# A change to a kernel

A Trainium2 kernel in Tile. Each change is traced through the code before it is run; then its result is given, and at the end why.

## The inputs

From the reference program:

~~~python
D_MODEL = 1024
BATCH = 1
SEQ = 256
DEPTH = 4
N_MIXERS = 3
N_MEM = 256
GRID_W = 64
HEAD_DIM = 64
ROPE_THETA = 10000.0
LN_EPS = 1e-5
RMS_EPS = 1e-6
MASK_VALUE = -1e30
FNET_GROUPS = 4
GQA_Q_HEADS = D_MODEL // HEAD_DIM
GQA_KV_HEADS = GQA_Q_HEADS // 4
Q_BLOCK = 128
DIL_PAIRS = ((128, 1), (512, 4), (2048, 16))
DIL_GROUPS = len(DIL_PAIRS)
DIL_HEADS = D_MODEL // HEAD_DIM
DIL_WIDTH = DIL_GROUPS * DIL_HEADS * HEAD_DIM
MEM_HEADS = 4
MEM_WIDTH = MEM_HEADS * HEAD_DIM
BRANCH_WIDTH = D_MODEL
INNER = BRANCH_WIDTH + MEM_WIDTH
TAIL = INNER + MEM_WIDTH
COLS_A = TAIL
COLS_B = GQA_Q_HEADS * HEAD_DIM + 2 * GQA_KV_HEADS * HEAD_DIM + TAIL
COLS_C = 3 * DIL_WIDTH + TAIL
N_LAYERS_A = (DEPTH + 2) // 3
N_LAYERS_B = (DEPTH + 1) // 3
N_LAYERS_C = DEPTH // 3
DEEPNORM_ALPHA = (2.0 * DEPTH) ** 0.25
DEEPNORM_BETA = (8.0 * DEPTH) ** -0.25
DEPTH_2 = 2
CHUNK = 128
D_MIX = D_MODEL
GMLP_HEADS = 4
GMLP_HEAD_DIM = 64
GMLP_W = GMLP_HEADS * GMLP_HEAD_DIM
SSD_HEADS = 6
def setup_inputs(seed=0):
    out = dict(first_inputs(seed))
    for name, value in second_inputs(seed + 1).items():
        if name != "x":
            out[name + "_2"] = value
    return out
def setup_inputs(seed=0):
    import zlib
    import numpy as np
    out = dict(_drawn_inputs(seed))
    spreads = {}
    factors = {'mem': 2.999,
     'w_mem_kv': 2.778,
     'q_norm_g': 8.0,
     'k_norm_g': 8.0,
     'gmlp_v_norm_g_2': 21.351,
     'gmlp_b_s_2': 8.0,
     'ssd_conv_b_2': 2.865,
     'ssd_norm_g_2': 4.023,
     'mla_q_norm_g_2': 8.0,
     'mla_kv_norm_g_2': 8.0,
     'final_norm_g_2': 22.465,
     'norm_mlp_g_2': 2.864}
    for name, (base, spread) in spreads.items():
        noise = np.random.default_rng([zlib.crc32(name.encode()), seed]).standard_normal(out[name].shape)
        drawn = base * np.exp(spread * noise) if base else spread * noise
        out[name] = __import__('jax').numpy.asarray(drawn.astype(out[name].dtype))
    for name, factor in factors.items():
        out[name] = (out[name] * factor).astype(out[name].dtype)
    return out
~~~

## The kernel

This version passes the check below. Parts that the changes do not touch are left out, as marked.

~~~python
import math
from contextlib import ExitStack
import concourse.bass as bass
import concourse.tile as tile
from concourse import mybir
from concourse.masks import make_identity
from concourse._compat import with_exitstack
F32 = mybir.dt.float32
F32R = mybir.dt.float32r
BF16 = mybir.dt.bfloat16
AF = mybir.ActivationFunctionType
ALU = mybir.AluOpType
AX = mybir.AxisListType
PSUM = bass.MemoryType.PSUM
P = 128
T = 256
D = 1024
PC = 1024
DEPTH = 4
ALPHA = (2.0 * DEPTH) ** 0.25
LN_EPS = 1e-5
RMS_EPS = 1e-6
GELU_C = 0.044715
GELU_S = math.sqrt(2.0 / math.pi)
# ... lines 25 to 36 left out
        for key, n in LAYER2:
# ... lines 38 to 46 left out
ORDER = ((0, 1, 2, 3, 8, 9, 4, 5, 6, 7), (0, 1, 2, 3, 8, 9, 4, 5, 6, 7), (8, 9, 0, 1, 2, 3, 4, 5, 6, 7))
END_ORDER = ((4, 0, 8), (3, 2, 6), (4, 4, 4), (3, 2, 6), (3, 4, 4), (3, 4, 4))
P_ORDER = (0, 1, 5, 6, 7, 2, 3, 4)
WIDTH = dict(memT=1024, wmem=1024, dftc=516, dftt=768, a=1024, b=1024, c=1024, o=1024, cq=844, ckv=1024,
             qb=576, kvb=768, xs=768, bc=1024, uv=1024, z=768, ws=512, p=1024, m1=1024, m2=1024)
def width(key):
    return WIDTH[key] if key in WIDTH else WIDTH[key[:-1]]
def used(key):
    return 512 if key.startswith("dftt") else width(key)
@with_exitstack
def kernel_body(ctx: ExitStack, tc: tile.TileContext, x_in, wall, vec, tabs, small, out, dbg=None):
    nc = tc.nc
    V, A, G, PE = nc.vector, nc.scalar, nc.gpsimd, nc.tensor
    pool = lambda name, bufs, **kw: ctx.enter_context(tc.tile_pool(name=name, bufs=bufs, **kw))
    cst = pool("cst", 1)
    scratch = pool("dram", 1, space=bass.MemoryType.DRAM).tile([T, D], F32, name="scratch")
    wp = pool("wp", 1)
    ab = pool("ab", 1)
    psum = pool("psum", 1, space=PSUM)
    def acc(shape):
        return psum.tile(shape, F32, tag="acc", name="acc", bufs=3)
    def scp(shape):
        return psum.tile(shape, F32, tag="sc", name="sc", bufs=2)
    def tpp(shape):
        return psum.tile(shape, F32, tag="tp", name="tp", bufs=2)
    def pvp(shape):
        return psum.tile(shape, F32, tag="pv", name="pv", bufs=1)
    def st(n, dt=F32):
        return ab.tile([P, n], dt, tag=f"st{n}", name=f"st{n}", bufs=8)
    def pt(shape, dt=F32):
        return ab.tile(shape, dt, tag="P", name="pt", bufs=4)
    def dump(name, ap, idx=None):
        if dbg is not None and name in dbg:
            d = dbg[name] if idx is None else dbg[name][idx]
            nc.sync.dma_start(d, ap)
# ... lines 82 to 85 left out
    NRAW, NW, AHEAD, HOLD = 4, 12, 2, 2
    def load_raw(n):
        key, _ = order[n]
        w = used(key)
        t = wp.tile([P, PC], F32, tag="raw", name="raw", bufs=NRAW)
        ins = nc.sync.dma_start(t[:, :w], wall[n][:, :w]).ins
        if key.startswith("ws"):
            G.affine_select(
                out=t[:, :w].rearrange("p (h t) -> p h t", h=4), in_=t[:, :w].rearrange("p (h t) -> p h t", h=4),
                pattern=[[0, 4], [1, P]], compare_op=ALU.is_ge, fill=0.0, base=0, channel_multiplier=-1)
        raws[n] = t
        return ins
    class Halves:
        def __init__(self, tiles, cut):
            self.tiles, self.cut = tiles, cut
        def __getitem__(self, at):
            p, c = at
            i = c.start // self.cut
            return self.tiles[i][p, c.start - i * self.cut:c.stop - i * self.cut]
    splits, late = [], dict(after=None, skip=0, n=0)
    def tail_of_chain():
        late["skip"] -= 1
        if late["skip"] < 0 and late["n"] > 0:
            late["n"] -= 1
            return tc.issue_after(late["after"])
        return ExitStack()
    def split_w(n):
        key, _ = order[n]
# ... lines 114 to 116 left out
        for c in (slice(0, cut), slice(cut, w)):
            k = c.stop - c.start
            h = wp.tile([P, PC // 2], F32R, tag="wh", name="wh", bufs=NW)
            l = wp.tile([P, PC // 2], F32R, tag="wl", name="wl", bufs=NW)
# ... lines 121 to 124 left out
            if len(splits) > HOLD:
                for i, before in zip((ih, il), splits[-1 - HOLD]):
                    tc.add_manual_dep(i, before.name, mybir.DependencyInfo(
# ... lines 128 to 132 left out
    def behind():
        return tc.issue_after(urgent[0]) if urgent[0] is not None else ExitStack()
    def W(key, i, ahead=AHEAD):
        n = where[(key, i)]
        while state["split"] <= min(n + ahead, len(order) - 1):
            while state["raw"] <= min(state["split"] + 1, len(order) - 1):
                load_raw(state["raw"])
                state["raw"] += 1
            split_w(state["split"])
            state["split"] += 1
        return wts[n]
    def split(h, l, src, scale=None, eng=None):
        if scale is None:
            A.copy(out=h, in_=src)
            return (eng or V).tensor_tensor(out=l, in0=src, in1=h.bitcast(F32), op=ALU.subtract).ins
        else:
            A.activation(out=h, in_=src, func=AF.Copy, scale=scale)
            return (eng or V).scalar_tensor_tensor(
                out=l, in0=src, scalar=scale, in1=h.bitcast(F32), op0=ALU.mult, op1=ALU.subtract).ins
    def pool_sub(out, a, b):
        G.tensor_tensor(out=out, in0=a, in1=b, op=ALU.subtract)
    def pool_add(out, a, b):
        G.tensor_tensor(out=out, in0=a, in1=b, op=ALU.add)
    done = [None]
    class Group:
        def __init__(self, out, n, bank=None):
            self.out, self.bank = out, bank if bank is not None else {}
            self.bank["n"] = self.bank.get("n", 0) + 3 * n
        def add(self, a, b):
            (ah, al), (bh, bl) = a, b
            bk = self.bank
            for s, m in ((ah, bh), (ah, bl), (al, bh)):
                i = bk["i"] = bk.get("i", 0) + 1
                done[0] = PE.matmul(out=self.out, lhsT=s, rhs=m, start=(i == 1), stop=(i == bk["n"]), skip_group_check=True).ins
    sc_read = []
    def add_pairs(pairs):
        last, before = None, sc_read[-2:]
        for ga, a0, b0, gb_, a1, b1 in pairs:
            for n in range(3):
                for gr, (ah, al), (bh, bl) in ((gb_, a1, b1), (ga, a0, b0)):
                    s, m = ((ah, bh), (ah, bl), (al, bh))[n]
                    bk = gr.bank
                    i = bk["i"] = bk.get("i", 0) + 1
                    with (tc.high_priority() if True else ExitStack()):
                        with (tc.issue_after(last) if last is not None else ExitStack()):
                            last = PE.matmul(out=gr.out, lhsT=s, rhs=m, start=(i == 1), stop=(i == bk["n"]), skip_group_check=True).ins
                    for r in before:
                        tc.add_manual_dep(last, r.name, mybir.DependencyInfo(
                            mybir.DependencyClass.Sync, mybir.DependencyReason.DATA))
                    before = []
    def hl(pair, f):
        return f(pair[0]), f(pair[1])
    END = object()
    def run(steps):
        while True:
            try:
                next(steps)
            except StopIteration as e:
                return e.value
    def weave(fill, pairs, per, depth):
        pairs, live, more = list(pairs), [], True
        while more or pairs or live:
            for _ in range(per):
                more = more and next(fill, END) is not END
            live = [g for g in live if next(g, END) is not END]
            if pairs and len(live) < depth and pairs[0][0]():
                g = pairs.pop(0)[1]()
                next(g)
                live.append(g)
    ident = cst.tile([P, P], F32, name="ident")
    make_identity(nc, ident)
    mhalf = cst.tile([P, 12], F32, name="mhalf")
    G.memset(mhalf, -0.5)
    x = cst.tile([P, 2, D], F32, name="x")
    xTh = cst.tile([P, 8, T], F32R, name="xTh")
    xTl = cst.tile([P, 8, T], F32R, name="xTl")
    for n in range(4):
        load_raw(n)
    nc.sync.dma_start(x[:, 0, :], x_in[0:P, :])
    with tc.issue_after(load_raw(4)):
        nc.sync.dma_start(x[:, 1, :], x_in[P:2 * P, :])
    state["raw"] = 5
    def bcast(dst, off, n):
        nc.sync.dma_start(dst, vec[off:off + n].partition_broadcast(P))
    normed = [None]
    def rsqrt(src, n, mul, eps, res=None):
        o = res if res is not None else st(n)
        v = st(n)
        G.tensor_scalar(out=v, in0=src, scalar1=mul, scalar2=eps, op0=ALU.mult, op1=ALU.add)
        G.tensor_tensor(out=o, in0=v, in1=mhalf[:, 0:n], op=ALU.pow)
        return o
    def transpose_x(hf, blk, src, order_):
        tp = scp([P, 4, P])
        for j in range(4):
            PE.transpose(tp[:, j, :], src[:, j * P:(j + 1) * P], ident)
        k = slice(4 * blk, 4 * blk + 4)
        if order_ == "seq":
            for j in range(4):
                f = lambda t: t[:, 4 * blk + j, hf * P:(hf + 1) * P].rearrange("p (a b c) -> p a b c", a=8, b=4, c=4)
                r = split(f(xTh), f(xTl), tp[:, j, :].rearrange("p (c b a) -> p a b c", a=8, b=4, c=4))
        else:
            c = slice(hf, T, 2) if order_ == "class" else slice(hf * P, (hf + 1) * P)
            r = split(xTh[:, k, c], xTl[:, k, c], tp)
        sc_read.append(r)
    def mm_out(dst, key, ys, npieces, by_class=False, ready=lambda i: True, n_end=0):
        gr, last = {}, npieces - 4
        keep, skip, n_late = END_ORDER[n_end]
        for hf in range(2):
            for blk in range(2):
                gr[hf, blk] = Group((tpp if hf + blk == 2 else acc)([P, 512]), npieces)
        def go(i, hf, blks=(0, 1)):
            w = W(key, i, AHEAD if i < last else 0)
            for blk in blks:
                gr[hf, blk].add(hl(ys(i), lambda t: t[:, hf::2] if by_class else t[:, hf * P:(hf + 1) * P]),
                                hl(w, lambda t: t[:, blk * 512:(blk + 1) * 512]))
        for i in range(last):
            while not ready(i):
                yield
            go(i, 0)
            go(i, 1)
            yield
        while not all(ready(i) for i in range(last, npieces)):
            yield
        for hf in range(2):
            for blk in range(2):
                for i in range(last, npieces):
                    with (tc.issue_after(first) if hf and i >= npieces - keep else ExitStack()):
                        go(i, hf, (blk,))
                mid = done[0]
                with behind():
                    dst(hf, blk, gr[hf, blk].out)
            if hf == 0:
                first = mid
                urgent[0] = normed[0]
                W(key, npieces - 1)
            else:
                late.update(after=normed[0], skip=skip, n=n_late)
            yield
        urgent[0] = None
    ssx = {}
    def square(hf, b):
        if b == 0:
            ssx[hf] = st(2)
        j = pt([P, 512])
        A.activation(out=j, in_=x[:, hf, b * 512:(b + 1) * 512], func=AF.Square, scale=1.0 / 32,
                     accum_out=ssx[hf][:, b:b + 1])
    def rms_x(hf):
        v, r = st(1), st(1)
        G.tensor_scalar(out=v, in0=ssx[hf][:, 0:1], scalar1=ssx[hf][:, 1:2], scalar2=RMS_EPS, op0=ALU.add, op1=ALU.add)
        G.tensor_tensor(out=r, in0=v, in1=mhalf[:, 0:1], op=ALU.pow)
        return r
    def norm_x(hf, g):
        r = rms_x(hf)
        for b in range(2):
            c = slice(b * 512, (b + 1) * 512)
            t = pt([P, 512])
            normed[0] = V.scalar_tensor_tensor(out=t, in0=x[:, hf, c], scalar=r, in1=g[:, c], op0=ALU.mult, op1=ALU.mult).ins
            transpose_x(hf, b, t, None)
    def load_gn(off):
        t = ab.tile([P, D], F32, tag="gn", name="gn", bufs=1)
        bcast(t, off, D)
        return t
    gn = [None]
    zero = cst.tile([P, 512], BF16, name="zero")
    G.memset(zero, 0.0)
    def keep_warm(n):
        t = scp([P, 512])
        for i in range(n):
            PE.matmul(out=t, lhsT=zero[:, 0:P], rhs=zero, start=(i == 0), stop=(i == n - 1))
    p1 = ExitStack()
    pool1 = p1.enter_context(tc.tile_pool(name="p1", bufs=1))
    def ph(shape, dt=F32R):
        return pool1.tile(shape, dt, tag="ph", name="ph", bufs=20)
    sg = pool1.tile([P, 10, T], F32, name="sg")
    mkT = [pool1.tile([P, 2, T], F32R, name=f"mkT{i}") for i in range(2)]
    mv = [pool1.tile([P, 2, T], F32R, name=f"mv{i}") for i in range(2)]
    rtab = pool1.tile([P, 2, 4, 64], F32, name="rtab")
    mask = pool1.tile([P, 2, 512], BF16, name="mask")
    def load_gb(i):
        ts = [ph([P, 512], F32) for _ in range(4)]
        for n, t in enumerate(ts):
            bcast(t, 2048 * i + 512 * n, 512)
        return ts
    bn = {}
    def stats(hf, b):
        if b == 0:
            bn[hf] = ab.tile([P, 2, 6], F32, tag="bn", name="bn", bufs=2)
        V.bn_stats(out=bn[hf][:, b, :], in_=x[:, hf, b * 512:(b + 1) * 512])
    def layer_norm(hf, gb, order_=None):
        s6 = bn[hf]
        ms = st(2)
# ... lines 324 to 358 left out
    for hf in range(2):
# ... lines 360 to 362 left out
    dump("h0", x)
    def proj_N(key, blk, hf_major=False, rows_=None):
        ps = [acc([P, 512]) for _ in range(2)]
        gr = [Group(ps[hf], 8) for hf in range(2)]
        rows_ = rows_ or (lambda t, k, hf: t[:, k, hf * P:(hf + 1) * P])
        def go(i, hf):
            w = W(key, 4 * blk + i)
            for kk in range(2):
                k = 2 * i + kk
                gr[hf].add((rows_(xTh, k, hf), rows_(xTl, k, hf)), hl(w, lambda t: t[:, kk * 512:(kk + 1) * 512]))
        for n, (i, hf) in enumerate([(i, hf) for hf in range(2) for i in range(4)] if hf_major else
                                    [(i, hf) for i in range(4) for hf in range(2)]):
            go(i, hf)
            if n % 2:
                yield
        return ps
    def proj_T(key, blk, alloc=None):
        ps = [(alloc or acc)([P, 2, T]) for _ in range(2)]
# ... lines 381 to 392 left out
    def gate(ps, c0):
        th = ab.tile([P, 2, T], F32, tag="th", name="th", bufs=2)
# ... lines 395 to 409 left out
    def pt_tiles():
        return (ab.tile([P, 512], F32R, tag="PTh", name="PTh", bufs=3),
                ab.tile([P, 512], F32R, tag="PTl", name="PTl", bufs=3))
    def transpose_bank(srcs):
        tp = tpp([P, 512])
        n = 0
        for off, s in srcs:
            PE.transpose(tp[:, off:off + P], s, ident)
            n = max(n, off + P)
        h, l = pt_tiles()
        split(h[:, :n], l[:, :n], tp[:, :n])
        return h, l
    ys = {}
    def finish_y(c):
        t = ph([P, 2, T])
        A.copy(out=t[:, 0, :], in_=sg[:, c, :])
        pool_sub(t[:, 1, :], sg[:, c, :], t[:, 0, :].bitcast(F32))
        ys[c] = t
    def finish(pv, c):
        for e in range(2):
            r = slice(64 * e, 64 * e + 64)
            if c in has_gate:
                V.scalar_tensor_tensor(out=sg[r, c, :], in0=pv[r, e, :], scalar=0.5, in1=sg[r, c, :],
                                       op0=ALU.mult, op1=ALU.mult)
            else:
                A.copy(out=sg[r, c, :], in_=pv[r, e, :])
        (has_y if c in has_gate else has_branch).add(c)
    def pair_dense(q, k, v, bias_scale, c):
# ... lines 438 to 465 left out
        finish(pv, c)
    def memory_pair(qm, i):
        rows = lambda e: slice(64 * e, 64 * e + 64)
        return pair_dense(lambda e, hf: hl(qm, lambda t: t[rows(e), i, hf * P:(hf + 1) * P]),
                          lambda e: hl(mkT, lambda t: t[rows(e), i, :]),
                          lambda kc: hl(mv, lambda t: t[:, kc, i * P:(i + 1) * P]), None, 8 + i)
    def tail(key, blk0, by_class=False):
        half = lambda hf: slice(hf, T, 2) if by_class else slice(hf * P, (hf + 1) * P)
        ps = yield from proj_N(key, blk0, True, lambda t, k, hf: t[:, k, half(hf)])
        qm = (ph([P, 2, T]), ph([P, 2, T]))
        for hf in range(2):
            t = pool1.tile([P, 512], F32, tag="tq", name="tq", bufs=2)
            th = pool1.tile([P, 256], F32, tag="tqh", name="tqh", bufs=2)
            with tc.high_priority():
                A.activation(out=t[:, 0:256], in_=ps[hf][:, 0:256], func=AF.Copy, scale=0.125)
                A.activation(out=th, in_=ps[hf][:, 256:512], func=AF.Tanh, scale=0.5)
                V.scalar_tensor_tensor(out=t[:, 256:512], in0=th, scalar=1.0, in1=ps[hf][:, 256:512], op0=ALU.add, op1=ALU.mult)
            tp = tpp([P, 4, P])
            for j in range(4):
                PE.transpose(tp[:, j, :], t[:, j * P:(j + 1) * P], ident)
            split(qm[0][:, :, half(hf)], qm[1][:, :, half(hf)], tp[:, 0:2, :])
            A.copy(out=sg[:, 8:10, half(hf)], in_=tp[:, 2:4, :])
        has_gate.update((8, 9))
        return qm
    def gates(key, blk):
        for b in range(2):
            ps = yield from proj_T(key, blk + b)
            for j in range(2):
                gate(ps[j], 4 * b + 2 * j)
    def out_and_norm(i, order_, next_order=None):
        gb = []
        def add(hf, blk, ps):
            c = slice(blk * 512, (blk + 1) * 512)
            with tc.high_priority():
                V.scalar_tensor_tensor(out=x[:, hf, c], in0=x[:, hf, c], scalar=ALPHA, in1=ps, op0=ALU.mult, op1=ALU.add)
                stats(hf, blk)
                if blk == 1:
                    layer_norm(hf, gb, next_order)
        def ready(n):
            if order_[n] not in has_y:
                return False
            if n == 5 and not gb:
                gb.extend(load_gb(i + 1))
                if next_order == "rms":
                    gn[0] = load_gn(10496)
            for c in order_[n:n + 3]:
                if c in has_y and c not in ys:
                    finish_y(c)
            return True
        ys.clear()
        yield from mm_out(add, f"o{i}", lambda n: (ys[order_[n]][:, 0, :], ys[order_[n]][:, 1, :]), 10, i == 2, ready, i)
        for t in (has_gate, has_branch, has_y):
            t.clear()
        dump(f"h{i + 1}", x)
    def layer_fourier(i):
        j = i // 3
        key = f"a{j}"
        dc = W(f"dftc{j}", 0)
        dt_ = [W(f"dftt{j}", n) for n in range(2)]
        uv = []
        mid = ph([P, 2, 2, P])
        G.memset(mid.bitcast(F32), 0.0)
        for g in range(4):
            uh, ul = ph([P, 2, 258]), ph([P, 2, 258])
            for hf in range(2):
                tp = tpp([P, 258])
                gr = Group(tp, 2)
                for kc in range(2):
                    k = 2 * g + kc
                    gr.add((xTh[:, k, hf * P:(hf + 1) * P], xTl[:, k, hf * P:(hf + 1) * P]),
                           hl(dc, lambda t: t[:, kc * 258:(kc + 1) * 258]))
                split(uh[:, hf, :], ul[:, hf, :], tp)
            for n, t in enumerate((uh, ul)):
                G.tensor_copy(out=mid[:, n, :, 32 * g:32 * g + 1], in_=t[:, :, 128:129])
            uv.append((uh, ul))
        qm = run(tail(key, 0))
        odd = [pool1.tile([P, 2, T], F32, tag="odd", name="odd", bufs=2) for _ in range(2)]
        def positions(g):
            sp = scp([P, 2, T])
            bk = {}
            for part in range(2):
# ... lines 547 to 553 left out
            o = odd[g // 2][:, g % 2, :]
            sc_read.append(V.tensor_tensor(out=o, in0=sp[:, 0, :], in1=r, op=ALU.subtract).ins)
            G.dma_start(sg[0:127, 2 * g + 1, :], o[1:128])
        def middle():
            sp = scp([P, T])
            gr = Group(sp, 2)
            for kc in range(2):
                gr.add(hl((mid[:, 0], mid[:, 1]), lambda t: t[:, kc, :]), hl(dt_[kc], lambda t: t[:, 0:T]))
            r = pt([P, T])
            sc_read.append(A.copy(out=r, in_=sp).ins)
            G.dma_start(sg[127:128, 1:8:2, :], r[0:128:32, :])
            has_branch.update(range(8))
        def fill():
            for g in range(4):
                positions(g)
                yield
            middle()
            yield from gates(key, 1)
            yield from out_and_norm(i, ORDER[0], "rms" if i == DEPTH - 1 else None)
        weave(fill(), [(lambda: True, lambda m=m: memory_pair(qm, m)) for m in range(2)], 2, 2)
    def rope(ps, n, cos, sin, w, eng=None):
        t1 = ab.tile([P, 512], F32, tag="t1", name="t1", bufs=2)
        t2 = ab.tile([P, 512], F32, tag="t2", name="t2", bufs=2)
        v = lambda t: t[:, :n * 64].rearrange("p (n d) -> p n d", d=64)
        b = lambda t: t.unsqueeze(1).to_broadcast([P, n, 64])
        src = ps.rearrange("p (n d) -> p n d", d=64)
        with tc.high_priority():
            V.tensor_tensor(out=v(t1), in0=src, in1=b(cos), op=ALU.mult)
            V.tensor_tensor(out=v(t2), in0=src, in1=b(sin), op=ALU.mult)
        four = lambda t: t[:, :n * 64].rearrange("p (n t w) -> p n t w", t=2, w=w)
        for s in range(2):
            pool_add(four(t1)[:, :, s, :], four(t1)[:, :, s, :], four(t2)[:, :, 1 - s, :])
        return t1
    def sum_squares(ps, n, dst):
        sq = pt([P, n, 64])
        with tc.high_priority():
            A.activation(out=sq, in_=ps.rearrange("p (n d) -> p n d", d=64), func=AF.Square)
        V.tensor_reduce(out=dst, in_=sq, axis=AX.X, op=ALU.add)
    def layer_gqa(i):
        key = "b"
        tab, gqk = ph([P, 2, 4, 64], F32), ph([P, 4, 64], F32)
        bcast(gqk.rearrange("p a d -> p (a d)"), 10240, 256)
        for hf in range(2):
            for s in range(2):
                V.tensor_tensor(out=tab[:, hf, 2 * s, :], in0=rtab[:, hf, 0, :], in1=gqk[:, s, :], op=ALU.mult)
                V.tensor_tensor(out=tab[:, hf, 2 * s + 1, :], in0=rtab[:, hf, 1, :], in1=gqk[:, s, :], op=ALU.mult)
        ps = run(proj_N(key, 0, True))
        kT = [[ph([P, 2, T]) for _ in range(2)] for _ in range(2)]
        vd = [[ph([P, 4, 2, 64]) for _ in range(2)] for _ in range(2)]
        for hf in range(2):
            ss = st(4)
# ... lines 605 to 615 left out
            for n in range(4):
                PE.transpose(tp[:, n, :], kd[:, n].rearrange("p e d -> p (e d)"), ident)
            for n in range(2):
                c = slice(hf * P, (hf + 1) * P)
                split(kT[n][0][:, :, c], kT[n][1][:, :, c], tp[:, 2 * n:2 * n + 2, :])
        qT = {}
        qs = pool1.tile([P, 16, 2], F32, name="qs")
        rows = lambda e: slice(64 * e, 64 * e + 64)
        def queries(b):
            ps = yield from proj_N(key, 1 + b)
            for n in range(2):
                qT[2 * b + n] = (ph([P, 2, T]), ph([P, 2, T]))
            for hf in range(2):
                ss = st(8)
# ... lines 630 to 634 left out
                for n in range(4):
                    PE.transpose(tp[:, n, :], rq[:, n * P:(n + 1) * P], ident)
                c = slice(hf * P, (hf + 1) * P)
                for n in range(2):
                    t = qT[2 * b + n]
                    split(t[0][:, :, c], t[1][:, :, c], tp[:, 2 * n:2 * n + 2, :])
        def pair(c):
            kv = c // 2
            return pair_dense(
                lambda e, hf: hl(qT[c // 2], lambda t: t[rows(e), c % 2, hf * P:(hf + 1) * P]),
                lambda e: hl(kT[kv // 2], lambda t: t[rows(e), kv % 2, :]),
                lambda kc: hl(vd[kc], lambda t: t[:, kv].rearrange("p e d -> p (e d)")),
                lambda e: qs[:, 2 * c + e, :], c)
        ready = set()
        def fill():
            for b in range(2):
                yield from queries(b)
            ready.update(range(8))
            qm.append((yield from tail(key, 3)))
            ready.update((8, 9))
            yield from gates(key, 4)
            yield from out_and_norm(i, ORDER[1], "class")
        qm = []
        weave(fill(), [(lambda c=c: c in ready, lambda c=c: pair(c) if c < 8 else memory_pair(qm[0], c - 8))
                       for c in ORDER[1]], 1, 3)
    def pair_dilated(qk, v, c):
        rows = lambda e: slice(64 * e, 64 * e + 64)
        pr = {}
        for hf in range(2):
            hc = slice(hf * P, (hf + 1) * P)
            sc, bk = [scp([P, 512]) for _ in range(2)], [{}, {}]
            gs = [[Group(sc[e][:, 0:T] if g == 0 else sc[e][:, P + g * P:2 * P + g * P], 1, bk[e]) for g in range(3)]
                  for e in range(2)]
            todo = []
            for g in (2, 1, 0):
                kc = slice(0, T) if g == 0 else hc
                a, b = [(hl(qk[g], lambda t: t[rows(e), 0, hc]), hl(qk[g], lambda t: t[rows(e), 1, kc])) for e in range(2)]
                todo.append((gs[0][g], *a, gs[1][g], *b))
            add_pairs(todo)
            for e in range(2):
                p = pt([P, 512])
                nm, sm, r = st(1), st(1), st(1)
                sc_read.append(V.tensor_tensor_reduce(out=p, in0=sc[e], in1=mask[:, hf, :], scale=-0.125, scalar=3.0e38,
                                                      op0=ALU.add, op1=ALU.min, accum_out=nm).ins)
                A.activation(out=p, in_=p, func=AF.Exp, bias=nm, scale=-1.0, accum_out=sm)
# ... lines 680 to 689 left out
        for kc in range(2):
            for s, m in ((0, 0), (0, 1), (1, 0)):
                PE.matmul(out=pv, lhsT=v[0][:, s, kc, :], rhs=pts[kc][m], start=(n == 0), stop=False,
                          skip_group_check=True)
                n += 1
        for g in (1, 2):
            for hf in range(2):
                for s, m in ((0, 0), (0, 1), (1, 0)):
                    n += 1
                    PE.matmul(out=pv[:, :, hf * P:(hf + 1) * P], lhsT=v[g][:, s, hf, :],
                              rhs=pts[1 + g][m][:, hf * T:(hf + 1) * T], start=False, stop=(n == tot),
                              skip_group_check=True)
        finish(pv, c)
    def layer_dilated(i):
        key = "c"
        kinds = []
        for p in range(8):
            kinds += [(p, "q", 0), (p, "k", 0), (p, "q", 1), (p, "k", 1), (p, "q", 2), (p, "k", 2)]
            kinds += [(p, "v", 0), (p, "v", 1), (p, "v", 2)]
        roped, vt, qm = {}, {}, []
        def projections(b):
            ps = yield from proj_N(key, 1 + b)
            cur = kinds[4 * b:4 * b + 4]
            s = 0
            while s < 4:
                e = s
                while e < 4 and (cur[e][1] == "v") == (cur[s][1] == "v") and cur[e][0] == cur[s][0]:
                    e += 1
                for hf in range(2):
                    src = ps[hf][:, s * P:e * P]
                    if cur[s][1] != "v":
                        r = rope(src, 2 * (e - s), rtab[:, hf, 2, :], rtab[:, hf, 3, :], 32)
                        for n in range(s, e):
                            roped[cur[n], hf] = r[:, (n - s) * P:(n - s + 1) * P]
                    else:
                        for n in range(s, e):
                            if cur[n] not in vt:
                                vt[cur[n]] = ph([P, 2, 2, P])
                            t = vt[cur[n]]
                            with tc.high_priority():
                                split(t[:, 0, hf, :], t[:, 1, hf, :], ps[hf][:, n * P:(n + 1) * P])
                s = e
            for p in range(8):
                for g in range(3):
                    kk = [(p, "q", g), (p, "k", g)]
                    if all((a, 0) in roped for a in kk):
                        tp = scp([P, 2, T])
                        for s, a in enumerate(kk):
                            for hf in range(2):
                                PE.transpose(tp[:, s, hf * P:(hf + 1) * P], roped.pop((a, hf)), ident)
                        t = (ph([P, 2, T]), ph([P, 2, T]))
                        sc_read.append(split(t[0], t[1], tp))
                        vt[p, "qk", g] = t
        def fill():
            qm.append((yield from tail(key, 0, True)))
            for b in range(18):
                yield from projections(b)
            yield from gates(key, 19)
            yield from out_and_norm(i, ORDER[2], "seq")
        def ready(c):
            return bool(qm) if c >= 8 else (c, "v", 2) in vt
        def pair(c):
            if c >= 8:
                return memory_pair(qm[0], c - 8)
            return pair_dilated([vt.pop((c, "qk", g)) for g in range(3)], [vt.pop((c, "v", g)) for g in range(3)], c)
        weave(fill(), [(lambda c=c: ready(c), lambda c=c: pair(c)) for c in ORDER[2]], 2, 3)
        for hf in range(2):
            for c in range(4):
                nc.gpsimd.dma_start(
                    scratch[hf * P:(hf + 1) * P, :].rearrange("(a b c) d -> c b a d", a=8, b=4, c=4)[c],
                    x[32 * c:32 * c + 32, hf, :])
        for hf in range(2):
            nc.gpsimd.dma_start(x[:, hf, :], scratch[hf * P:(hf + 1) * P, :])
    layer_fourier(0)
    nc.scalar.dma_start(rtab, tabs[:, 0:512].rearrange("p (h k d) -> p h k d", h=2, k=4))
    for hf in range(2):
# ... lines 766 to 771 left out
    p1.close()
    sc_read.clear()
    p2 = ctx.enter_context(tc.tile_pool(name="p2", bufs=1))
    def ph2(shape, dt=F32R):
        return p2.tile(shape, dt, tag="ph2", name="ph2", bufs=12)
    r2 = p2.tile([P, 2, 2, 32], F32, name="r2")
    nc.scalar.dma_start(r2, tabs[:, 1536:1664].rearrange("p (h k d) -> p h k d", h=2, k=2))
    cmask = p2.tile([P, T], F32, name="cmask")
    nc.scalar.dma_start(cmask, tabs[:, 1664:1920])
    tri = p2.tile([P, P], F32, name="tri")
# ... lines 782 to 784 left out
    identb = p2.tile([P, P], BF16, name="identb")
    smaskb = p2.tile([P, P], BF16, name="smaskb")
    A.copy(out=identb, in_=ident)
    A.copy(out=smaskb, in_=smask)
    def load_g(off, n, tag, bufs=1):
        t = p2.tile([P, n], F32, tag=tag, name=tag, bufs=bufs)
        bcast(t, off, n)
        return t
    def proj2_N(key, n, kper, hf_major=False):
        ps = [acc([P, n]) for _ in range(2)]
        gr = [Group(ps[hf], 8) for hf in range(2)]
        m = 8 // kper
        for i, hf in [(i, hf) for hf in range(2) for i in range(m)] if hf_major else [(i, hf) for i in range(m) for hf in range(2)]:
            w = W(key, i)
            for kk in range(kper):
                k = kper * i + kk
                gr[hf].add((xTh[:, k, hf * P:(hf + 1) * P], xTl[:, k, hf * P:(hf + 1) * P]),
                           hl(w, lambda t: t[:, kk * n:(kk + 1) * n]))
            if hf:
                yield
        return ps
    def proj2_T(key, n, kper):
        nch = n // P
        banks = [acc([P, 2, T]) for _ in range((nch + 1) // 2)]
        ps = [banks[c // 2][:, c % 2, :] for c in range(nch)]
        bk = [{} for _ in banks]
        gr = [Group(ps[c], 8, bk[c // 2]) for c in range(nch)]
        for i in range(8 // kper):
            w = W(key, i)
            for c in range(nch):
                for kk in range(kper):
                    gr[c].add(hl(w, lambda t: t[:, kk * n + c * P:kk * n + (c + 1) * P]),
                              (xTh[:, kper * i + kk, :], xTl[:, kper * i + kk, :]))
            yield
        return ps
    def rms_rows(src, n, mul, eps):
        j, ss = pt([P, n]), st(1)
        A.activation(out=j, in_=src, func=AF.Square, accum_out=ss)
        return rsqrt(ss, 1, mul, eps)
    def rope32(dst, src, n, hf, r=None):
        t1 = ab.tile([P, n, 2, 16], F32, tag="t1", name="t1", bufs=2)
        t2 = ab.tile([P, n, 2, 16], F32, tag="t2", name="t2", bufs=2)
        f = lambda t: t.rearrange("p n t w -> p n (t w)")
        b = lambda k: r2[:, hf, k, :].unsqueeze(1).to_broadcast([P, n, 32])
        for k, t in enumerate((t1, t2)):
            if r is None:
                V.tensor_tensor(out=f(t), in0=src, in1=b(k), op=ALU.mult)
            else:
                V.scalar_tensor_tensor(out=f(t), in0=src, scalar=r, in1=b(k), op0=ALU.mult, op1=ALU.mult)
        for s in range(2):
            pool_add(dst[:, :, 16 * s:16 * s + 16], t1[:, :, s, :], t2[:, :, 1 - s, :])
    def layer2(l):
        VO = 10496 + l * 3712
# ... lines 838 to 842 left out
        gn[0] = load_gn(VO + 2688)
        cw = p2.tile([P, 29], F32, tag="cw", name="cw", bufs=2)
# ... lines 845 to 849 left out
        rn = p2.tile([P, 2, 2], F32, tag="rn", name="rn")
        kr = p2.tile([P, 2, 1, 32], F32, tag="kr", name="kr")
        dtr = p2.tile([P, 2, 6], F32, tag="dtr", name="dtr")
        cqT = [ph2([P, 2, T]) for _ in range(3)]
        ckvT = [ph2([P, 2, T]) for _ in range(2)]
        def low_rank(ps, n, g, dst, k):
            for hf in range(2):
                j, ss, t = pt([P, 128 * n]), st(1), pt([P, 128 * n])
                A.activation(out=j, in_=ps[hf][:, 0:128 * n], func=AF.Square, accum_out=ss)
                V.tensor_tensor(out=t, in0=ps[hf][:, 0:128 * n], in1=g, op=ALU.mult)
                tp = tpp([P, n, P])
                for c in range(n):
                    PE.transpose(tp[:, c, :], t[:, c * P:(c + 1) * P], ident)
                for c in range(n):
                    split(dst[c][:, 0, halves[hf]], dst[c][:, 1, halves[hf]], tp[:, c, :])
                rsqrt(ss, 1, 1.0 / (128 * n), RMS_EPS, rn[:, k, hf:hf + 1])
        ps = run(proj2_N(f"cq{l}", 422, 2, True))
        for hf in range(2):
# ... lines 868 to 870 left out
        ps = run(proj2_N(f"ckv{l}", 256, 4))
        low_rank(ps, 2, gckv, ckvT, 1)
        d12 = dtr.rearrange("p c h -> p (c h)")
        dt12 = p2.tile([P, 12], F32, tag="dt12", name="dt12")
        dta = p2.tile([P, 12], F32, tag="dta", name="dta")
        nacol = p2.tile([P, 12], F32, tag="nacol", name="nacol")
# ... lines 877 to 884 left out
        for kk in range(8, 0, -1):
# ... lines 886 to 895 left out
        PE.matmul(out=pcol, lhsT=tri, rhs=dta, start=True, stop=True)
        eacol = p2.tile([P, 6], F32, tag="eacol", name="eacol")
        V.tensor_scalar(out=nacol, in0=pcol, scalar1=-1.0, scalar2=None, op0=ALU.mult)
        A.activation(out=eacol, in_=pcol[:, 6:12], func=AF.Exp)
        dec = [p2.tile([P, 6, P], F32, tag="dec", name="dec", bufs=2) for _ in range(2)]
# ... lines 901 to 913 left out
        xb = p2.tile([P, 5, T], F32, tag="xb", name="xb")
        BC = [ph2([P, 2, T]) for _ in range(2)]
        def conv(pss, c0):
            for c, src in enumerate(pss, c0):
                A.activation(out=xb[:, c, :], in_=src, func=AF.Identity, scale=cw[:, 4 * c + 3:4 * c + 4],
                             bias=cw[:, 20 + c:21 + c])
                for s in range(1, 4):
                    V.scalar_tensor_tensor(out=xb[:, c, s:], in0=src[:, :T - s], scalar=cw[:, 4 * c + 3 - s:4 * c + 4 - s],
                                           in1=xb[:, c, s:], op0=ALU.mult, op1=ALU.add)
                th = ab.tile([P, T], F32, tag="th", name="th", bufs=2)
                A.activation(out=th, in_=xb[:, c, :], func=AF.Tanh, scale=0.5)
                V.scalar_tensor_tensor(out=xb[:, c, :], in0=th, scalar=1.0, in1=xb[:, c, :], op0=ALU.add, op1=ALU.mult)
                if c >= 3:
                    split(BC[c - 3][:, 0, :], BC[c - 3][:, 1, :], xb[:, c, :], 0.5)
        q32, k32 = {}, {}
        vT = [p2.tile([P, 2, 384], F32R, tag=f"vT{s}", name="vT") for s in range(2)]
        def heads():
            wq = [W(f"qb{l}", n) for n in range(3)]
            wk = [W(f"kvb{l}", n) for n in range(2)]
            for hf in range(2):
                hc = halves[hf]
                q32[hf] = p2.tile([P, 6, 96], F32, tag="q32", name="q32", bufs=2)
                k32[hf] = p2.tile([P, 6, 96], F32, tag="k32", name="k32", bufs=2)
# ... lines 937 to 1001 left out
        zs = p2.tile([P, 2, 384], F32, tag="zs", name="zs")
        y1 = [p2.tile([P, 384], F32, tag="y1", name="y1", bufs=2) for _ in range(2)]
# ... lines 1004 to 1019 left out
        def weights(c, pcb):
            for g in range(2):
                w = dec[c][:, 3 * g:3 * g + 3, :]
                V.tensor_tensor(out=w, in0=w, in1=pcb[g][:, c, :].unsqueeze(1).to_broadcast([P, 3, P]), op=ALU.mult)
            wT[c] = (p2.tile([P, 6, P], F32R, tag="wTh", name="wTh"), p2.tile([P, 6, P], F32R, tag="wTl", name="wTl"))
            split(wT[c][0], wT[c][1], dec[c])
# ... lines 1026 to 1050 left out
        def ssd():
# ... lines 1052 to 1060 left out
            Bk = [p2.tile([P, P], F32R, tag=f"Bk{s}", name=f"Bk{s}") for s in range(2)]
# ... lines 1062 to 1089 left out
            wT[1] = (p2.tile([P, 6, P], F32R, tag="wTh", name="wTh"), p2.tile([P, 6, P], F32R, tag="wTl", name="wTl"))
# ... lines 1091 to 1095 left out
        def add(hf, blk, ps):
            c = slice(blk * 512, (blk + 1) * 512)
            with tc.high_priority():
                V.tensor_tensor(out=x[:, hf, c], in0=x[:, hf, c], in1=ps, op=ALU.add)
                square(hf, blk)
                if blk == 1:
                    norm_x(hf, gn[0])
# ... lines 1103 to 1105 left out
        def spatial():
            ps = yield from proj2_N(f"uv{l}", 512, 2)
            for hf in range(2):
                a, th = pt([P, 512]), ab.tile([P, 512], F32, tag="th", name="th", bufs=2)
# ... lines 1110 to 1120 left out
        def state_inputs():
            pbc = yield from proj2_T(f"bc{l}", 256, 4)
            pxs = yield from proj2_T(f"xs{l}", 384, 2)
            decay()
            conv(pbc, 3)
            conv(pxs, 0)
            convolved.append(True)
        def state_gate():
            ps = yield from proj2_N(f"z{l}", 384, 2)
            for hf in range(2):
                th = ab.tile([P, 384], F32, tag="th", name="th", bufs=2)
                A.activation(out=th, in_=ps[hf], func=AF.Tanh, scale=0.5)
                V.scalar_tensor_tensor(out=zs[:, hf, :], in0=th, scalar=1.0, in1=ps[hf], op0=ALU.add, op1=ALU.mult)
            gated_z.append(True)
# ... lines 1135 to 1151 left out
        def rest():
            yield from mm_out(add, f"p{l}", lambda n: (ycat[P_ORDER[n]][:, 0, :], ycat[P_ORDER[n]][:, 1, :]), 8,
                              ready=lambda n: P_ORDER[n] in ycat, n_end=4 + l)
        def fill():
            yield from state_inputs()
            yield from state_gate()
            yield from spatial_out()
            yield from rest()
# ... lines 1160 to 1180 left out
        def up(b):
            ps = run(proj_T(f"m1{l}", b, alloc=tpp))
            for j in range(2):
                s = pt([P, 2, T])
                A.activation(out=s, in_=ps[j], func=AF.Relu)
                V.tensor_tensor(out=s, in0=s, in1=ps[j], op=ALU.mult)
                h_, l_ = ph2([P, 2, T]), ph2([P, 2, T])
                split(h_, l_, s)
                for k in range(2):
                    hid[4 * b + 2 * j + k] = (h_[:, k, :], l_[:, k, :])
        gr = {}
        for hf in range(2):
            for blk in range(2):
                gr[hf, blk] = Group((acc if hf == 0 else scp)([P, 512]), 32)
        def down(n, hf, blks=(0, 1)):
            w = W(f"m2{l}", n)
            for blk in blks:
                gr[hf, blk].add(hl(hid[n], lambda t: t[:, hf * P:(hf + 1) * P]),
                                hl(w, lambda t: t[:, blk * 512:(blk + 1) * 512]))
        up0()
        gn[0] = load_gn(10496 + (l + 1) * 3712)
# ... lines 1202 to 1222 left out
    for hf in range(2):
# ... lines 1224 to 1235 left out
def _tables():
# ... lines 1237 to 1250 left out
    def cs(pos, dim):
        f = (10000.0 ** (-(np.arange(0, dim, 2, dtype=np.float32) / np.float32(dim)))).astype(np.float32)
        a = (pos.astype(np.float32)[:, None] * f[None, :]).astype(np.float32).astype(np.float64)
        return np.cos(a), np.sin(a)
    def tabs(c, s):
        return np.concatenate([c, c], 1), np.concatenate([s, -s], 1)
# ... lines 1257 to 1261 left out
    NEG = -1e30
    mask = np.full((2, 128, 512), NEG)
    p = np.arange(256)
    for hf in range(2):
# ... lines 1266 to 1280 left out
def _layout(inp):
    import numpy as np
    I = {k: np.asarray(v) for k, v in inp.items()}
# ... lines 1284 to 1287 left out
    def put(key, i, a):
        a = a.reshape(128, -1)
        assert a.shape[1] == width(key), (key, a.shape)
        wall[pos[(key, i)], :, :a.shape[1]] = a
    def cols(key, w, idx, ncol, kper):
        K = w.shape[0] // 128
        n = 0
        for b in range(0, len(idx), ncol):
            blk = w[:, idx[b:b + ncol]].reshape(K // kper, kper, 128, -1).transpose(0, 2, 1, 3)
            for piece in blk:
                put(key, n, piece)
                n += 1
    def rows(key, w, idx):
        w = w[idx].reshape(-1, 128, w.shape[1])
        for n, piece in enumerate(w):
            put(key, n, piece)
# ... lines 1304 to 1357 left out
def build(shapes, dbg_names=()):
    import concourse.bacc as _bacc
    import concourse.tile as _tile
    nc = _bacc.Bacc("TRN2", target_bir_lowering=False, num_devices=1)
    ap = {k: nc.dram_tensor(f"in_{k}_dram", s, F32, kind="ExternalInput").ap() for k, s in shapes.items()}
    out = nc.dram_tensor("out_0_dram", (256, 1024), F32, kind="ExternalOutput").ap()
    dbg = {n: nc.dram_tensor(f"dbg_{n}", (128, 2, 1024), F32, kind="ExternalOutput").ap() for n in dbg_names}
    with _tile.TileContext(nc, schedule_with_timeline_sim=True) as tc:
        kernel_body(tc, ap["x_in"], ap["wall"], ap["vec"], ap["tabs"], ap["small"], out, dbg=dbg or None)
    return nc
def kernel(**inputs):
    from concourse.bass_utils import run_bass_kernel_spmd as _run
    a = _layout(inputs)
    nc = build({k: v.shape for k, v in a.items()})
    r = _run(nc, [{f"in_{k}_dram": v for k, v in a.items()}], core_ids=[0])
    return r.results[0]["out_0_dram"].reshape(1, 256, 1024)
~~~

## The check

Each version is built for the chip and then run in the instruction-level simulator with its race detector on. The run must end, and the outputs must be finite and agree with the reference within bounds. A version can fail by a data race, a semaphore race, a deadlock, NaN or inf, wrong values, a read of memory that it has not written, or a refusal by the build. The simulator fills memory that was never written with NaN and refuses most reads of bytes that still belong to an earlier tile. Tile gives a tile its slot at its first write; tiles of one tag take their slots in the order in which the code first writes them, while other ready work may be reordered; a deadlock over slots is found when the kernel is built. The race detector takes semaphore waits and drains, with what follows from them, as order. Queue order serves between TensorE's matmuls and transposes, except in the row-tile case below; on another engine it does not order a compute instruction's write after an earlier compute instruction's read, whatever the distance. It also counts as data races, when nothing orders them, two engines on one PSUM bank and 32-partition quadrant, reads included; two matmuls from different row tiles of one tiling mode into one bank and quadrant; and two Pool instructions in which different Q7 cores both read or both write the same 16 partitions, the cores being counted from each operand's start partition. A wait on an engine's compute instruction covers its earlier compute instructions. Most reads of SBUF or PSUM bytes last written under another tensor's name are refused, padding included.

## Change 1, to the kernel above

~~~diff
--- before.py
+++ after.py
@@ -224,15 +224,11 @@
     def transpose_x(hf, blk, src, order_):
         tp = scp([P, 4, P])
         for j in range(4):
-            PE.transpose(tp[:, j, :], src[:, j * P:(j + 1) * P], ident)
+            to = tp[:, j, :].rearrange("p (a b c) -> p c b a", a=8, b=4, c=4) if order_ == "seq" else tp[:, j, :]
+            PE.transpose(to, src[:, j * P:(j + 1) * P], ident)
         k = slice(4 * blk, 4 * blk + 4)
-        if order_ == "seq":
-            for j in range(4):
-                f = lambda t: t[:, 4 * blk + j, hf * P:(hf + 1) * P].rearrange("p (a b c) -> p a b c", a=8, b=4, c=4)
-                r = split(f(xTh), f(xTl), tp[:, j, :].rearrange("p (c b a) -> p a b c", a=8, b=4, c=4))
-        else:
-            c = slice(hf, T, 2) if order_ == "class" else slice(hf * P, (hf + 1) * P)
-            r = split(xTh[:, k, c], xTl[:, k, c], tp)
+        c = slice(hf, T, 2) if order_ == "class" else slice(hf * P, (hf + 1) * P)
+        r = split(xTh[:, k, c], xTl[:, k, c], tp)
         sc_read.append(r)
     def mm_out(dst, key, ys, npieces, by_class=False, ready=lambda i: True, n_end=0):
         gr, last = {}, npieces - 4
@@ -707,8 +703,30 @@
             kinds += [(p, "q", 0), (p, "k", 0), (p, "q", 1), (p, "k", 1), (p, "q", 2), (p, "k", 2)]
             kinds += [(p, "v", 0), (p, "v", 1), (p, "v", 2)]
         roped, vt, qm = {}, {}, []
+        waiting = []
+        def flush():
+            with tc.issue_after(done[0]):
+                for p, g, rs in waiting:
+                    tp = scp([P, 2, T])
+                    for n, r in enumerate(rs):
+                        PE.transpose(tp[:, n // 2, (n % 2) * P:(n % 2 + 1) * P], r, ident)
+                    t = (ph([P, 2, T]), ph([P, 2, T]))
+                    sc_read.append(split(t[0], t[1], tp))
+                    vt[p, "qk", g] = t
+            waiting.clear()
+        def behind_half(steps):
+            n = 0
+            while True:
+                try:
+                    next(steps)
+                except StopIteration as e:
+                    return e.value
+                n += 1
+                if n == 2:
+                    flush()
+                yield
         def projections(b):
-            ps = yield from proj_N(key, 1 + b)
+            ps = yield from behind_half(proj_N(key, 1 + b))
             cur = kinds[4 * b:4 * b + 4]
             s = 0
             while s < 4:
@@ -733,21 +751,16 @@
                 for g in range(3):
                     kk = [(p, "q", g), (p, "k", g)]
                     if all((a, 0) in roped for a in kk):
-                        tp = scp([P, 2, T])
-                        for s, a in enumerate(kk):
-                            for hf in range(2):
-                                PE.transpose(tp[:, s, hf * P:(hf + 1) * P], roped.pop((a, hf)), ident)
-                        t = (ph([P, 2, T]), ph([P, 2, T]))
-                        sc_read.append(split(t[0], t[1], tp))
-                        vt[p, "qk", g] = t
+                        waiting.append((p, g, [roped.pop((a, hf)) for a in kk for hf in range(2)]))
         def fill():
             qm.append((yield from tail(key, 0, True)))
             for b in range(18):
                 yield from projections(b)
+            flush()
             yield from gates(key, 19)
             yield from out_and_norm(i, ORDER[2], "seq")
         def ready(c):
-            return bool(qm) if c >= 8 else (c, "v", 2) in vt
+            return bool(qm) if c >= 8 else all((c, *k) in vt for k in (("qk", 0), ("qk", 1), ("qk", 2), ("v", 2)))
         def pair(c):
             if c >= 8:
                 return memory_pair(qm[0], c - 8)
~~~

### Trace

1. Hunks in order.
 - `transpose_x`: for "seq" the PE transpose now writes a permuted view of `tp` (tag "sc", PSUM). One flat `split` then reads it into `xTh`/`xTl`.
 - `layer_dilated`: new `waiting`, `flush` and `behind_half`. `flush` allocates "sc" tiles and "ph" pairs, and its instructions sit under `tc.issue_after(done[0])`.
 - `projections`: `proj_N` is wrapped in `behind_half`, so `flush` runs at its second yield.
 - The q/k transposes are replaced by `waiting.append(...)`, which holds slices of rope's `t1` tiles (tag "t1", bufs=2).
 - `fill` gains a final `flush()`, and `ready(c)` now tests the qk keys too.

2. Permuted transpose. The old read put source position 32c+8b+a at destination 16a+4b+c. The new view `rearrange("p (a b c) -> p c b a", a=8, b=4, c=4)` visits elements in (c,b,a) order at address 16a+4b+c, so transposed column 32c+8b+a lands there. The values agree. Is a stepped PSUM output legal? The Trainium skill restricts stepped transpose outputs only for 1- and 2-byte elements; these are fp32, 512 bytes of one bank per j. A multi-dimensional output beside a flat operand also occurs in the printed `PE.matmul(out=pv[:, :, hf * P:(hf + 1) * P], ...)`. The reader's layout then equals the written layout. Nothing wrong here.

3. Which slices are deferred, and for how long? `kinds` has nine entries per p: q0 k0 q1 k1 q2 k2 v0 v1 v2. `cur = kinds[4 * b:4 * b + 4]` gives:
 - b=0: p0 q0 k0 q1 k1.
 - b=1: p0 q2 k2 v0 v1.
 - b=2: p0 v2, then p1 q0 k0 q1.
 - b=3: p1 k1 q2 k2, then v0.
 - b=4: p1 v1 v2, then p2 q0 k0.
 Each q/k run calls `rope` once per hf, so each of these b takes two "t1" tiles, filling both buffers. `return t1` with slices `r[:, (n - s) * P:...]` means that `roped` holds the t1 bytes themselves.

4. First trips. b=0: tail's projection is done, rope writes t1 hf0 and hf1, and `waiting` gets (0,0) and (0,1). b=1: at the second yield `flush` transposes both pairs, which are the last readers of b=0's t1. Rope of b=1 then claims the two slots. `done[0]` there is a b=1 matmul into `ps[1]`. Its "acc" slot needs only b=0's banks, and b=0's rope is free to run. This trip progresses.

5. b=2: `flush` in its projection transposes (0,2), which frees b=1's t1. Rope of b=2 writes t1 with three column blocks per hf: p1 q0, k0, q1. Only g=0 is complete, so `waiting` gets (1,0), while (1,"q",1) stays in `roped` for both hf. Both t1 buffers now contain an unread q1 slice.

6. b=3: `flush` transposes (1,0). That leaves q1 still to be read from b=2's tiles. Next come `rope(src, ...)` for k1 q2 k2, hf0, whose first write is `V.tensor_tensor(out=v(t1), in0=src, ...)`. It needs a t1 slot, and both are held by b=2's tiles until q1 has been transposed. Where is that transpose now? After rope, (1,1) and (1,2) are appended to `waiting`, and the transposes are written in the `flush` of b=4. Before the change they stood in b=3 with no edge to any later matmul. The q1 transposes came first in their bank (`for s, a in enumerate(kk)` takes q before k), so they could be scheduled ahead of rope's slot claim.

7. Can the transpose of q1 still move ahead in the new code? Inputs: q1 from b=2 is ready and an "sc" bank can be had. The remaining edge is `with tc.issue_after(done[0])`: every PE instruction in the block must follow `done[0]`. `proj_N` is called without hf_major, so its order is (0,0),(0,1),(1,0),(1,1), yielding at odd n. At the second yield the last `Group.add` was `gr[1].add` for i=1, so `done[0]` is a b=4 matmul into `ps[1]`. `next(steps)` runs immediately before `flush`, so nothing else has overwritten it.

8. Can that matmul run? It needs an "acc" bank, `bufs=3`. In b=3 two banks are `ps[0]` and `ps[1]`. `ps[0]` is read by `rope` hf0, which waits for t1, and `ps[1]` by `rope` hf1, which also waits for t1. Neither is released, since a tile is freed only after all its accessors. One bank is left: b=4's `ps[0]` takes it, written first in (0,0). `ps[1]` of b=4 has none.

9. The ring is closed. Transpose of p1 q1 hf0 waits for `done[0]` (b=4, ps[1]); that waits for an acc bank from b=3; that waits for b=3's rope; that waits for b=2's t1; that waits for the transpose of p1 q1. Does any freedom of schedule open it? Slots within a tag go in code order, the two t1 buffers and three acc banks are fixed, and the edge on `done[0]` is explicit. `tc.high_priority()` around rope's reads changes priority, not slots. Extra "acc" use by woven pairs would only take more banks; the body of `pair_dense` is partly left out, but cannot supply a bank. So the cycle holds on every schedule.

10. Remaining places, briefly. The final `flush()` after b=17 follows p7 v0 v1 v2 kinds; `waiting` may be empty and the block then traces nothing. `ready(c)` asks for all keys popped by `pair`: qk 0..2, and v 2, written after v 0 and v 1 in code. That guards against a KeyError. Both `split` outputs in `flush` are fresh "ph" pairs written before `vt[p, "qk", g]` is set.

11. Weighing: the permuted transpose is sound and the readiness test consistent. The deferral collides with the split of p1's q1 and k1 between b=2 and b=3, and the ring of step 9 arises on every schedule while the kernel is being built, before any value is computed. The forecast is a slot deadlock found by the build.

Verdict before the run: it deadlocks (chance of passing: 4 in 100).

### Result

The version deadlocked.

~~~text
DeadlockException: Deadlock detected!
Tile gn_8402 (needed by I-8403, InstDMACopy from kernel.py::216) is waiting for a slot of tag 'gn' (without tag= or offset=, a tile's tag is its name) of pool 'ab' (bufs=1); all of that tag's slots are held by gn_8171.
Tile t1_3985 (needed by I-3987, InstTensorTensor from kernel.py::577) is waiting for a slot of tag 't1' (without tag= or offset=, a tile's tag is its name) of pool 'ab' (bufs=2); all of that tag's slots are held by t1_3802, t1_3808.
Tile wh_4193 (needed by I-4195, InstTensorCopy from kernel.py::121) is waiting for a slot of tag 'wh' (without tag= or offset=, a tile's tag is its name) of pool 'wp' (bufs=12); all of that tag's slots are held by wh_3907, wh_3911, wh_3929, wh_3933, wh_4006, wh_4010, wh_4028, wh_4032, wh_4104, wh_4108, wh_4126, wh_4130.
Tile acc_4003 (needed by I-4020, InstMatmult from kernel.py::166) is waiting for a slot of tag 'acc' (without tag= or offset=, a tile's tag is its name) of pool 'psum' (bufs=3); all of that tag's slots are held by acc_3814, acc_3815, acc_4002.
Tile raw_4302 (needed by I-4303, InstDMACopy from kernel.py::91) is waiting for a slot of tag 'raw' (without tag= or offset=, a tile's tag is its name) of pool 'wp' (bufs=4); all of that tag's slots are held by raw_4124, raw_4191, raw_4213, raw_4280.
If the tiles on a line above must be live at the same time, raise bufs= for their tag or give some of them another tag.
  line 1384, in kernel: nc = build({k: v.shape for k, v in a.items()})
  line 1378, in build: with _tile.TileContext(nc, schedule_with_timeline_sim=True) as tc:
~~~

## Trying a fix

Step 9 found this ring: t1_3985 is b=3's rope tile, t1_3802 and t1_3808 are b=2's; acc_4003, wanted by I-4020, is b=4's ps[1], behind acc_3814 and acc_3815. The repair is to transpose a lone q in the next flush, without waiting for its k.

~~~diff
--- before.py
+++ after.py
@@ -704,14 +704,17 @@
             kinds += [(p, "v", 0), (p, "v", 1), (p, "v", 2)]
         roped, vt, qm = {}, {}, []
-        waiting = []
+        waiting, half = [], {}
         def flush():
             with tc.issue_after(done[0]):
-                for p, g, rs in waiting:
-                    tp = scp([P, 2, T])
-                    for n, r in enumerate(rs):
-                        PE.transpose(tp[:, n // 2, (n % 2) * P:(n % 2 + 1) * P], r, ident)
-                    t = (ph([P, 2, T]), ph([P, 2, T]))
-                    sc_read.append(split(t[0], t[1], tp))
-                    vt[p, "qk", g] = t
+                for p, kind, g, rs in waiting:
+                    tp = scp([P, T])
+                    for hf, r in enumerate(rs):
+                        PE.transpose(tp[:, hf * P:(hf + 1) * P], r, ident)
+                    if kind == "q":
+                        half[p, g] = (ph([P, 2, T]), ph([P, 2, T]))
+                    s, t = int(kind == "k"), half[p, g]
+                    sc_read.append(split(t[0][:, s, :], t[1][:, s, :], tp))
+                    if s:
+                        vt[p, "qk", g] = half.pop((p, g))
             waiting.clear()
         def behind_half(steps):
@@ -751,6 +754,7 @@
                 for g in range(3):
                     kk = [(p, "q", g), (p, "k", g)]
-                    if all((a, 0) in roped for a in kk):
-                        waiting.append((p, g, [roped.pop((a, hf)) for a in kk for hf in range(2)]))
+                    for a in kk:
+                        if (a, 0) in roped:
+                            waiting.append((*a, [roped.pop((a, hf)) for hf in range(2)]))
         def fill():
             qm.append((yield from tail(key, 0, True)))
~~~

Every slice roped in b is now read by the flush of b+1, written before that projection's own rope, so both t1 slots come free in code order. No tile size or bufs= changes. A split pair claims its two ph tiles one projection earlier; the count stays at 20 provided older pairs have finished as before. The smaller sc tiles still have one recorded reader each. Untested so far is the permuted transpose's run. A pass is likely. Chance of passing: 80 in 100.

The patched version passed the check.

The passing run confirms that transposing a lone q in the next `flush` opens the ring, with the permuted transpose kept; it was not run on a chip. The patch cures the fault for the check. It costs one more "sc" tile and one more `split` per q/k pair, since each half takes its own "sc" tile. "No tile size or bufs= changes" is wrong about the size: these "sc" tiles go from `[P, 2, T]` to `[P, T]`, though each still takes a whole bank, and no `bufs=` changes. "Every slice roped in b is now read by the flush of b+1" fails for b=17, which the final `flush()` reads. The "ph" proviso guesses at left-out pair lines.

## Why change 1 failed

The deciding rule is the check's: slots of a tag go in code order, and a slot is free only once every reader of its tile has run. With `bufs=2`, rope of one projection needs all reads of the previous projection's tiles to be possible before it.

Before the change, the q1 transposes were written after b=3's rope but had no edge to a later matmul. They came first in their bank, so they could be scheduled ahead of rope's slot claim. The change put them under `tc.issue_after(done[0])`, behind a matmul that itself waited on that rope.

On a chip. The build stops while the instructions are being ordered, so no program exists and nothing reaches a chip.

The trace in hindsight. Step 6 decided it, with steps 7 to 9 closing the ring.

Step 10 is false in "after b=17 follows p7 v0 v1 v2 kinds; `waiting` may be empty". `kinds` has 72 entries, and b=17 covers 68 to 71: p7 k2, v0, v1, v2. In the failing version (7,2) is appended there, so the final `flush()` has one pair to write. In the patched version it has the k2 half.

Step 9's remark on woven pairs leans on the left-out part of `pair_dense`, and the ring does not need it. The deadlocked run computes no values, but the patched version keeps the permuted transpose of step 2 unchanged, so its values are within the check's bounds.

To carry over. When reads of pooled tiles are deferred behind a later matmul, count the slots held until that matmul can run, the group that straddles two trips included, and check that the matmul's own bank does not wait on a writer needing those slots.
